# A change to a kernel

A Trainium2 kernel in Tile. Each change is traced through the code before it is run; then its result is given, and at the end why.

## The inputs

From the reference program:

~~~python
D_MODEL = 1024
BATCH = 1
SEQ = 256
DEPTH = 1
DEC_BATCH = 1
DEC_SEQ = 1024
PAST_LEN = 128
MIX_WIDTH = D_MODEL
ATTN_WIDTH = MIX_WIDTH // 2
CONV_WIDTH = MIX_WIDTH - ATTN_WIDTH
HEAD_DIM = 64
N_HEADS = ATTN_WIDTH // HEAD_DIM
DILATED_BRANCHES = ((128, 1), (512, 4), (2048, 16))
CONV_KERNEL = 31
D_FF = 2816
FFN_RESIDUAL_WEIGHT = 0.5
IN_PROJ_WIDTH = 3 * ATTN_WIDTH + 2 * CONV_WIDTH
RMS_EPS = 1e-6
LN_EPS = 1e-5
NEG_INF = -1e30
kernel_name = "hymba_longnet_conformer_encoder"
_drawn_inputs = setup_inputs
def setup_inputs(seed: int = 0) -> dict:
    key = jax.random.key(seed)
    ks = jax.random.split(key, 24)
    f32 = jnp.float32
    def nrm(k, shape, scale):
        return jax.random.normal(k, shape, f32) * scale
    def gain(k, n):
        return 1.0 + 0.1 * jax.random.normal(k, (DEPTH, n), f32)
    return {
        "x_prompt": jax.random.normal(ks[0], (BATCH, SEQ, D_MODEL), f32),
        "x_sample": jax.random.normal(ks[1], (DEC_BATCH, DEC_SEQ, D_MODEL), f32),
        "ffn1_pre_g": gain(ks[2], D_MODEL),
        "ffn1_w_gu": nrm(ks[3], (DEPTH, D_MODEL, 2 * D_FF), D_MODEL ** -0.5),
        "ffn1_w_down": nrm(ks[4], (DEPTH, D_FF, D_MODEL), D_FF ** -0.5),
        "ffn1_post_g": gain(ks[5], D_MODEL),
        "mix_pre_g": gain(ks[6], D_MODEL),
        "w_in": nrm(ks[7], (DEPTH, D_MODEL, IN_PROJ_WIDTH), D_MODEL ** -0.5),
        "conv_w": nrm(ks[8], (DEPTH, CONV_KERNEL, 1, CONV_WIDTH), CONV_KERNEL ** -0.5),
        "conv_b": nrm(ks[9], (DEPTH, CONV_WIDTH), 0.02),
        "conv_ln_g": gain(ks[10], CONV_WIDTH),
        "conv_ln_b": nrm(ks[11], (DEPTH, CONV_WIDTH), 0.02),
        "w_out": nrm(ks[12], (DEPTH, MIX_WIDTH, D_MODEL), MIX_WIDTH ** -0.5),
        "mix_post_g": gain(ks[13], D_MODEL),
        "ffn2_pre_g": gain(ks[14], D_MODEL),
        "ffn2_w_gu": nrm(ks[15], (DEPTH, D_MODEL, 2 * D_FF), D_MODEL ** -0.5),
        "ffn2_w_down": nrm(ks[16], (DEPTH, D_FF, D_MODEL), D_FF ** -0.5),
        "ffn2_post_g": gain(ks[17], D_MODEL),
        "final_g": gain(ks[18], D_MODEL),
    }
def setup_inputs(seed=0):
    import zlib
    import numpy as np
    out = dict(_drawn_inputs(seed))
    spreads = {}
    factors = {'conv_ln_b': 4.369}
    for name, (base, spread) in spreads.items():
        noise = np.random.default_rng([zlib.crc32(name.encode()), seed]).standard_normal(out[name].shape)
        drawn = base * np.exp(spread * noise) if base else spread * noise
        out[name] = __import__('jax').numpy.asarray(drawn.astype(out[name].dtype))
    for name, factor in factors.items():
        out[name] = (out[name] * factor).astype(out[name].dtype)
    return out
~~~

## The kernel

This version passes the check below. Parts that the changes do not touch are left out, as marked.

~~~python
from contextlib import ExitStack
import numpy as np
import concourse.bass as bass
import concourse.tile as tile
from concourse import mybir
from concourse.masks import make_identity
from concourse._compat import with_exitstack
F32 = mybir.dt.float32
F32R = mybir.dt.float32r
AF = mybir.ActivationFunctionType
OP = mybir.AluOpType
PSUM = bass.MemoryType.PSUM
DRAM = bass.MemoryType.DRAM
P = 128
D = 1024
KT = D // P
FF = 2816
NF = FF // P
NS = 1024
NPR = 256
NT = NS + NPR
NB = NT // P
TILES = ((0, 4), (4, 4), (8, 2))
AW = 512
NH = 8
HD = 64
CK = 31
PAD = CK // 2
NEG = -1e30
NV = 25
BGA, BGQ, BGV = 9, 4.4, 2.2
DV_G = (1, 4, 7)
def tables():
    p = np.arange(P)
    c, j = p // 32, p % 32
    n = np.arange(256)
    ks, kc, kj = n // 128, n // 32 % 4, n % 32
    ki = 32 * ks + kj - 16
    da = np.abs((4 * j + c)[:, None] - (4 * ki + kc)[None])
    near = (da <= 64) * 1
    x = np.arange(384)
    dr = np.abs(x[None] - 128 - p[:, None])
    cls = (dr <= 64) * 1 + (dr % 4 == 0) * 1
    pro = cls + (dr % 16 == 0) * 1
    s = 2.0 ** (-8.0 / NH)
    def tab(d, mult):
        return np.where(mult > 0, s * d - np.log(np.maximum(mult, 1)), -NEG)
    out = np.zeros((3, P, 768), np.float32)
    out[0, :, 0:384] = tab(4 * dr, cls)
    out[0, :, 384:768] = tab(dr, pro)
    for i, ok in enumerate((ki > -99, ki >= 0, ki < 32)):
        out[1, :, 256 * i:256 * i + 256] = tab(da, near * ok[None])
    out[2, :, 0:384] = 0.5 * np.log(np.maximum(cls, 1))
    out[2, :, 384:768] = 0.5 * np.log(np.maximum(pro, 1))
    return out
class Stream:
    def __init__(self, t, units, raw=None, ahead=2):
        self.t, self.units, self.rawp, self.ahead = t, units, raw, ahead
        self.raw, self.w, self.nl, self.nc = {}, {}, 0, 0
    def load_to(self, n):
        while self.nl < min(n, len(self.units)):
            src, shape, _ = self.units[self.nl]
            raw = (self.rawp or self.t.wp).tile([P, D], F32, name="raw", tag="raw", bufs=self.ahead)
            v = raw if len(shape) == 1 else raw.rearrange("p (a b) -> p a b", a=shape[0])
            self.t.nc.sync.dma_start(v, src)
            self.raw[self.nl] = raw
            self.nl += 1
    def conv_to(self, n):
        nc = self.t.nc
        while self.nc < min(n, len(self.units)):
            i = self.nc
            self.load_to(i + 1)
            raw = self.raw.pop(i)
            pool, tag = self.units[i][2] or (self.t.wp, "w")
            hi = pool.tile([P, D], F32R, name="whi", tag=tag)
            lo = pool.tile([P, D], F32R, name="wlo", tag=tag)
            nc.scalar.activation(hi, raw, AF.Copy)
            nc.vector.tensor_tensor(lo, raw, hi.bitcast(F32), op=OP.subtract)
            self.w[i] = hi, lo
            self.nc += 1
            self.load_to(i + 1 + self.ahead)
class Trunk:
    def __init__(self, tc, ctx, a):
        self.tc, self.nc, self.ctx, self.a = tc, tc.nc, ctx, a
        nc = self.nc
        self.const = ctx.enter_context(tc.tile_pool(name="const", bufs=1))
        self.ident = self.const.tile([P, P], F32, name="ident")
        make_identity(nc, self.ident)
        self.mhalf = self.const.tile([P, 1], F32, name="mhalf")
        nc.gpsimd.memset(self.mhalf, -0.5)
        self.zero = self.const.tile([P, 1], F32, name="zero")
        nc.gpsimd.memset(self.zero, 0.0)
        self.hp = ctx.enter_context(tc.tile_pool(name="hp", bufs=1))
        self.stp = ctx.enter_context(tc.tile_pool(name="stp", bufs=4))
        self.tp = ctx.enter_context(tc.tile_pool(name="tp", bufs=2))
        self.psg = ctx.enter_context(tc.tile_pool(name="psg", bufs=4, space=PSUM))
        self.psd = ctx.enter_context(tc.tile_pool(name="psd", bufs=2, space=PSUM))
        self.dp = ctx.enter_context(tc.tile_pool(name="dp", bufs=1, space=DRAM))
        self.hT = {}
        self.stages, self.live, self.ready, self.stale = (), [], [], set()
        self.bg = []
        self.mmn = 0
    def tmp(self, tag, shape=(P, D), dt=F32):
        return self.tp.tile(list(shape), dt, name=tag, tag=tag)
    def bank(self, name):
        return self.psg.tile([P, 512], F32, name=name, tag="g")
    def two_banks(self, name):
        return self.psd.tile([P, D], F32, name=name, tag="d")
    def background(self, us):
        while self.bg and us > 0:
            f, cost, _ = self.bg.pop(0)
            f()
            us -= cost
    def rows(self, prompt, sample, b):
        if b < 8:
            c, h = divmod(b, 2)
            return sample.rearrange("(i c) d -> c i d", c=4)[c, h * P:(h + 1) * P, :]
        return prompt[(b - 8) * P:(b - 7) * P, :]
    def new_hT(self, t):
        n = TILES[t][1] * P
        self.hT[t] = [self.hp.tile([P, KT, n], F32R, name=f"hT{t}{s}", tag=f"h{t}{s}") for s in "hl"]
    def mm3(self, out, lh, rh, first, last):
        mm = self.nc.tensor.matmul
        mm(out, lh[0], rh[0], start=first, stop=False)
        mm(out, lh[0], rh[1], start=False, stop=False)
        mm(out, lh[1], rh[0], start=False, stop=last)
    def rstd(self, src, junk, mul):
        nc = self.nc
        st = self.stp.tile([P, 2], F32, name="st", tag="st", bufs=8)
        nc.scalar.activation(junk, src, AF.Square, scale=D ** -0.5 / mul, accum_out=st[:, 0:1])
        nc.gpsimd.tensor_scalar(st[:, 0:1], st[:, 0:1], 1e-6 / (mul * mul), None, op0=OP.add)
        nc.gpsimd.tensor_tensor(st[:, 1:2], st[:, 0:1], self.mhalf, op=OP.pow)
        return st[:, 1:2]
    def scaled(self, out, x, r, g):
        self.nc.vector.scalar_tensor_tensor(out, x, r, g, op0=OP.mult, op1=OP.mult)
    def to_hT(self, b, src):
        nc = self.nc
        t = min(b // 4, 2)
        if b == TILES[t][0]:
            self.new_hT(t)
        o = (b - TILES[t][0]) * P
        for i in range(2):
            ps = self.bank("psT").rearrange("p (k m) -> p k m", k=4)
            for k in range(4):
                nc.tensor.transpose(ps[:, k], src[:, (4 * i + k) * P:(4 * i + k + 1) * P], self.ident)
            hi, lo = (z[:, 4 * i:4 * i + 4, o:o + P] for z in self.hT[t])
            nc.scalar.activation(hi, ps, AF.Copy)
            nc.vector.tensor_tensor(lo, ps, hi.bitcast(F32), op=OP.subtract)
    def gain(self, name):
        g = self.tmp("g")
        self.nc.sync.dma_start(g, self.a[name].to_broadcast([P, D]))
        return g
    def chain(self, src, xrows, mul, gpost, gnext, spill=None, out=None, inplace=True):
        nc = self.nc
        V = {}
        n = [0]
        def junk():
            n[0] += 1
            return self.tmp("x" if out is not None and n[0] % 2 else "tmp")
        def s1(b):
            x = self.tmp("x") if out is None else self.wp.tile([P, D], F32, name="xr", tag="w")
            tmp = junk()
            nc.sync.dma_start(x, xrows(b))
            V[b] = x, tmp, self.rstd(src(b), tmp, mul)
        def s2(b):
            x, tmp, r = V[b]
            y = src(b) if inplace else tmp
            self.scaled(y, src(b), r, gpost)
            if inplace:
                (nc.gpsimd if out is None or b in (0, 1, 2, 4, 6) else nc.vector).tensor_tensor(y, y, x, op=OP.add)
            else:
                nc.gpsimd.tensor_tensor(x, x, y, op=OP.add)
                y = x
            V[b] = y
        def s3(b):
            y = V[b]
            if spill is not None:
                nc.sync.dma_start(spill[b * P:(b + 1) * P, :], y)
            tmp = junk()
            V[b] = y, tmp, self.rstd(y, tmp, 1.0)
        def s4(b):
            y, tmp, r = V[b]
            if out is not None:
                self.scaled(y, y, r, gnext)
                nc.sync.dma_start(out(b), y)
                V.pop(b)
            else:
                self.scaled(tmp, y, r, gnext)
                V[b] = tmp
        def s5(b):
            if out is None:
                self.to_hT(b, V.pop(b))
        return s1, s2, s3, s4, s5
    def step(self):
        for i in range(len(self.live)):
            b, k = self.live[i]
            self.stages[k](b)
            self.live[i] = (b, k + 1)
        self.live = [(b, k) for b, k in self.live if k < len(self.stages)]
        if self.ready:
            b = self.ready.pop(0)
            self.stages[0](b)
            if len(self.stages) > 1:
                self.live.append((b, 1))
    def ensure(self, t):
        r = range(TILES[t][0], sum(TILES[t]))
        while any(b in r for b, _ in self.live) or any(b in r for b in self.ready):
            self.step()
    def finish(self):
        while self.live or self.ready:
            self.step()
    def first(self, y, gname):
        nc = self.nc
        g = []
        V = {}
        def load(b0, b1):
            for b in range(b0, b1):
                nc.sync.dma_start(y[b], self.rows(self.a["x_prompt"], self.a["x_sample"], b))
        def s1(b):
            V[b] = self.rstd(y[b], self.tmp("tmp" if b % 2 else "x"), 1.0)
        def s2(b):
            self.scaled(y[b], y[b], V.pop(b), g[0])
        def s3(b):
            self.to_hT(b, y[b])
        load(0, 2)
        g.append(self.gain(gname))
        load(2, 4)
        return load, (s1, s2, s3)
    def ffn_units(self, w_gu, w_down):
        wgu = w_gu.rearrange("(k p) f -> p k f", p=P)
        units = []
        for f in range(NF):
            units.append((wgu[:, :, f * P:(f + 1) * P], (KT, P), None))
            units.append((wgu[:, :, FF + f * P:FF + (f + 1) * P], (KT, P), None))
            units.append((w_down[f * P:(f + 1) * P, :], (D,), None))
        return units
    def ffn(self, pool, S, base, y, done, prep=None, order=(0, 1, 2)):
        nc = self.nc
        act = {}
        def gu(f, t):
            n = TILES[t][1] * P
            if f == 0:
                self.ensure(t)
            hh, hl = self.hT[t]
            ps = []
            for s in range(2):
                o = self.bank("psgu")
                wh, wl = (z.rearrange("p (k m) -> p k m", k=KT) for z in S.w[base + 3 * f + s])
                for c0 in range(0, n, 256 if f == 0 else n):
                    c = slice(c0, c0 + 256 if f == 0 else n)
                    for k in range(KT):
                        self.mm3(o[:, c], (wh[:, k], wl[:, k]), (hh[:, k, c], hl[:, k, c]), k == 0, k == KT - 1)
                ps.append(o)
                if s == 0 or t < 2:
                    self.step()
            S.conv_to(base + 3 * f + 4 + t)
            tag = "c" if t == 2 else ""
            s = pool.tile([P, 512], F32, name="sg", tag="sg", bufs=1)
            if f == NF - 1:
                tag = ""
            if f == NF - 1 and t == 0:
                ah, al = self.tmp("x", (P, n), F32R), self.tmp("tmp", (P, n), F32R)
            else:
                ah = pool.tile([P, n], F32R, name="ah", tag="ah" + tag, bufs=1 if tag else 2)
                al = pool.tile([P, n], F32R, name="al", tag="al" + tag, bufs=1 if tag else 2)
            nc.scalar.activation(s[:, :n], ps[0][:, :n], AF.Silu)
            nc.vector.tensor_tensor(s[:, :n], s[:, :n], ps[1][:, :n], op=OP.mult)
            nc.scalar.activation(ah, s[:, :n], AF.Copy)
            nc.vector.tensor_tensor(al, s[:, :n], ah.bitcast(F32), op=OP.subtract)
            act[f, t] = ah, al
        def dn(f, t):
            dh, dl = S.w[base + 3 * f + 2]
            ah, al = act.pop((f, t))
            b0, nb = TILES[t]
            for j in range(nb):
                o = self.two_banks("psd")
                bl = slice(j * P, (j + 1) * P)
                for h in range(2):
                    c = slice(h * 512, (h + 1) * 512)
                    self.mm3(o[:, c], (ah[:, bl], al[:, bl]), (dh[:, c], dl[:, c]), True, True)
                yb = y[b0 + j]
                if f == 0:
                    nc.scalar.activation(yb, o, AF.Copy)
                else:
                    nc.vector.tensor_tensor(yb, yb, o, op=OP.add)
        def dn2(f, t):
            d = [S.w[base + 3 * g + 2] for g in (f - 1, f)]
            x = [act.pop((g, t)) for g in (f - 1, f)]
            b0, nb = TILES[t]
            for j0 in range(0, nb, 2):
                o = [self.two_banks("psd") for _ in range(2)]
                for i in range(2):
                    for j in range(2):
                        bl = slice((j0 + j) * P, (j0 + j + 1) * P)
                        for h in range(2):
                            c = slice(h * 512, (h + 1) * 512)
                            self.mm3(o[j][:, c], (x[i][0][:, bl], x[i][1][:, bl]), (d[i][0][:, c], d[i][1][:, c]), i == 0, i == 1)
                for j in range(2):
                    self.step()
                    nc.vector.tensor_tensor(y[b0 + j0 + j], y[b0 + j0 + j], o[j], op=OP.add)
        L = NF - 1
        for f in range(L):
            if f == 3 and prep:
                prep()
            if f == 0 and order[0] == 2:
                for t in order:
                    gu(0, t)
                dn(0, 0)
                dn(0, 1)
                continue
            gu(f, 0)
            if f:
                dn(f - 1, 2)
            gu(f, 1)
            if f < L - 1:
                dn(f, 0)
            gu(f, 2)
            if f < L - 1:
                dn(f, 1)
        for t in range(3):
            gu(L, t)
            dn2(L, t)
            done(t)
    def w_in_units(self):
        w = self.a["w_in"].rearrange("(k p) f -> p k f", p=P)
        col = lambda c: (w[:, :, c:c + P], (KT, P), None)
        ab = lambda j: [col(3 * AW + j * P), col(4 * AW + j * P)]
        qk = lambda j: [col(j * P), col(AW + j * P)]
        vs = [(w[:, 2 * i:2 * i + 2, 2 * AW:3 * AW], (2, AW), None) for i in range(4)]
        return ab(0) + ab(1) + qk(0) + ab(2) + qk(1) + ab(3) + vs + qk(2) + qk(3)
    def w_in(self, pool, conv_pool, S, base, qd, kd, vd, cv):
        nc = self.nc
        NG = NT + 4 * PAD
        glu, cc = {}, []
        def mm_cols(o, u, t):
            n = TILES[t][1] * P
            hh, hl = self.hT[t]
            wh, wl = (z.rearrange("p (k m) -> p k m", k=KT) for z in S.w[base + u])
            for k in range(KT):
                self.mm3(o[:, :n], (wh[:, k], wl[:, k]), (hh[:, k, :n], hl[:, k, :n]), k == 0, k == KT - 1)
            return o[:, :n]
        U_AB, U_V, U_QK = (0, 2, 6, 10), 12, (4, 8, 16, 18)
        def glu_tile(j, t):
            n = TILES[t][1] * P
            self.ensure(t)
            while t == 0 and any(c == j - 2 for _, _, c in self.bg):
                self.background(0.1)
            if t == 0:
                glu[j] = pool.tile([P, NG], F32, name="glu", tag="glu", bufs=2)
                g = glu[j]
                nc.gpsimd.memset(g[:, 0:PAD], 0.0)
                nc.gpsimd.memset(g[:, PAD + NS:3 * PAD + NS], 0.0)
                nc.gpsimd.memset(g[:, NG - PAD:NG], 0.0)
# ... lines 354 to 358 left out
            s = pool.tile([P, 512], F32, name="sig", tag="sig", bufs=1)[:, :n]
# ... lines 360 to 368 left out
        def conv(j):
            if j == 0:
                self.finish()
                cc.append(conv_pool().tile([P, 4, NT], F32, name="cacc"))
# ... lines 373 to 376 left out
            V = {}
            def start():
                V["acc"] = self.two_banks("acc")
                nc.scalar.activation(c[:, 0:NS], gs(CK - 1), AF.Identity, scale=w(CK - 1), bias=cv[:, j, CK:CK + 1])
                nc.scalar.activation(c[:, NS:], gp(0), AF.Identity, scale=w(0), bias=cv[:, j, CK:CK + 1])
                nc.vector.tensor_scalar(V["acc"], gs(0), w(0), None, op0=OP.mult)
            def tap(k):
                nc.vector.scalar_tensor_tensor(V["acc"], gs(k), w(k), V["acc"], op0=OP.mult, op1=OP.add)
            def side(k):
                z = self.tmp("g")
                nc.scalar.activation(z, gs(k), AF.Copy, scale=w(k))
                nc.gpsimd.tensor_tensor(c[:, 0:NS], c[:, 0:NS], z, op=OP.add)
            def side4(ks):
                z = self.tmp("g", (P, 4, NPR))
                for i, k in enumerate(ks):
                    nc.scalar.activation(z[:, i], gp(k), AF.Copy, scale=w(k))
                for i in range(len(ks)):
                    nc.gpsimd.tensor_tensor(c[:, NS:], c[:, NS:], z[:, i], op=OP.add)
            def end():
                nc.vector.tensor_tensor(c[:, 0:NS], c[:, 0:NS], V["acc"], op=OP.add)
# ... lines 397 to 404 left out
        def norm_a(i, V):
            x = self.tmp("g", (P, 2, AW))
            V[i] = x
            for z in range(2):
# ... lines 409 to 411 left out
                st = self.stp.tile([P, 12], F32, name="bn", tag="bn")
# ... lines 413 to 417 left out
        def norm_b(i, V):
            x = V.pop(i)
            pt = self.two_banks("psnT").rearrange("p (j n) -> p j n", j=4)
            for j in range(4):
                for z in range(2):
                    nc.tensor.transpose(pt[:, j, z * P:(z + 1) * P], x[:, z, j * P:(j + 1) * P], self.ident)
            for j in range(4):
                nc.scalar.activation(cc[0][:, j, 2 * i * P:(2 * i + 2) * P], pt[:, j], AF.Silu,
                                     scale=cv[:, j, CK + 1:CK + 2], bias=cv[:, j, CK + 2:CK + 3])
        def qk_tile(j, isk, t):
            n = TILES[t][1] * P
            ps = mm_cols(self.bank("psqk"), U_QK[j] + isk, t)
            s = self.tmp("x", (P, 2, 512), F32R)[:, :, :n]
            sc = 1.0 if isk else -HD ** -0.5
            nc.scalar.activation(s[:, 0], ps, AF.Copy, scale=sc)
            nc.vector.scalar_tensor_tensor(s[:, 1], ps, sc, s[:, 0].bitcast(F32), op0=OP.mult, op1=OP.subtract)
            dst = (kd if isk else qd)[:, j * P:(j + 1) * P, TILES[t][0] * P:TILES[t][0] * P + n]
            nc.sync.dma_start(dst.rearrange("s f t -> f s t"), s.bitcast(F32))
# ... lines 436 to 446 left out
        def qk_all(j):
            for isk in range(2):
                for t in range(3):
                    qk_tile(j, isk, t)
                    if t == 1:
                        S.conv_to(base + U_QK[j] + isk + 3)
                    self.background(BGQ if t < 2 else BGQ / 2)
        def glu_all(j):
            for t in range(3):
                glu_tile(j, t)
                S.conv_to(base + U_AB[j] + 3 + min(t, 1))
                self.background(BGA if t < 2 else BGA / 2)
# ... lines 459 to 468 left out
        V = {}
# ... lines 470 to 499 left out
    def attn(self, qk, pool, rpool, qd, kd, vd, after):
        nc = self.nc
        mm = nc.tensor.matmul
        H = {}
        KW = 288
        bufs = []
        for i in range(2):
            q = qk[i].tile([P, NT], F32R, name=f"q{i}")
            qb = qk[i].tile([P, NS], F32R, name=f"qb{i}")
            k = [qk[i].tile([P, 5, KW], F32R, name=f"k{z}{i}") for z in "HL"]
            v = pool.tile([P, 19, P], F32, name=f"v{i}")
# ... lines 511 to 515 left out
        tab, half = [self.tmp("g", (P, 768)) for _ in range(2)], pool.tile([P, 768], F32, name="half")
# ... lines 517 to 529 left out
        def load_v(h):
            o = h % 2 * HD
            v = bufs[h % 2][3][:, :, o:o + HD]
            vh = vd[:, :, h * HD:(h + 1) * HD]
            for c in range(5):
                nc.sync.dma_start(v[:, 2 * c:2 * c + 2, :], vh[c, 16:272, :].rearrange("(b p) d -> p b d", p=P))
            for c in range(4):
                nc.sync.dma_start(v[c * 32:(c + 1) * 32, 10:19, :], vh[c].rearrange("(j i) d -> i j d", i=32))
        def next_tab(h, g):
            if h + 1 == NH:
                return
            if g == 4:
                nc.vector.scalar_tensor_tensor(tab[0], tab[0], 0.5, half, op0=OP.mult, op1=OP.subtract)
            elif g == 8:
                nc.gpsimd.tensor_scalar(tab[1], tab[1], 0.5, None, op0=OP.mult)
        def qk_group(h, g):
            d = H[h]
            if g == 0:
                d["st"] = self.stp.tile([P, 36], F32, name="ast", tag="ast", bufs=3)
                d["P"] = {}
            ps = self.bank("pss").rearrange("p (u n) -> p u n", u=2)
            pt = rpool.tile([P, 2, 256], F32, name="pr", tag="pr", bufs=8)
# ... lines 552 to 577 left out
        def exp_group(h, g):
            d = H[h]
            for u in (2 * g, 2 * g + 1):
                nc.scalar.activation(d["P"][u], d["P"][u], AF.Exp, bias=d["st"][:, 2 * u:2 * u + 1], scale=-1.0,
                                     accum_out=d["st"][:, 2 * u + 1:2 * u + 2])
            next_tab(h, g)
            if g == 8 and h + 2 < NH:
                load_qk(h + 2)
        def prompt_norm(h):
            d = H[h]
            nc.vector.reciprocal(d["st"][:, 17:21:2], d["st"][:, 17:21:2])
            for u in (8, 9):
                nc.vector.tensor_scalar(d["P"][u], d["P"][u], d["st"][:, 2 * u + 1:2 * u + 2], None, op0=OP.mult)
        def merge1(h):
# ... lines 592 to 595 left out
            sb = pool.tile([36, P], F32, name="asb", tag="asb", bufs=2)
            nc.scalar.activation(sb, ps[:36, :P], AF.Copy)
            sd = self.dp.tile([36, P], F32, name=f"sd{h}")
            nc.sync.dma_start(sd, sb)
            z = pool.tile([32, 4, 32], F32, name="az", tag="az", bufs=2)
# ... lines 601 to 604 left out
        def merge2(h):
            d = H[h]
            z = d["z"]
            y = pool.tile([32, 4, 32], F32, name="ay", tag="ay", bufs=2)
            v = nc.vector
            v.tensor_tensor(y[:, 3, :], z[:, 0, :], z[:, 2, :], op=OP.min)
            for i in range(2):
                v.tensor_tensor(y[:, i, :], y[:, 3, :], z[:, 2 * i, :], op=OP.subtract)
            d["y"] = y
        def merge3(h):
            nc.scalar.activation(H[h]["y"][:, 0:2, :], H[h]["y"][:, 0:2, :], AF.Exp)
        def merge4(h):
# ... lines 617 to 624 left out
            fd = self.dp.tile([2, NS], F32, name=f"fd{h}")
# ... lines 626 to 633 left out
        def evac(g, ps):
            pT = rpool.tile([P, 512], F32, name="pT", tag="pT", bufs=4)
            if g in DV_G:
                nc.vector.tensor_copy(pT, ps)
            else:
                nc.scalar.activation(pT, ps, AF.Copy)
            return pT
        def tr(ps, c0, x):
            nc.tensor.transpose(ps[:, c0:c0 + P], x, self.ident)
        def band(h, j, side):
            return H[h]["P"][10 + j - side][:, side * P:(side + 1) * P]
        GROUPS = ["c0", "c1", "c2", "c3", "pr", (2, 4), (6, 0, 8), (1, 3), (5, 7)]
        def t_group(h, g):
# ... lines 647 to 662 left out
            d["T", g] = evac(g, ps)
        def pv(out, d, blk, T, c0, n, first, last):
            mm(out, d["v"][:, blk, :], T[:, c0:c0 + n], start=bool(first), stop=bool(last))
        def pv_group(h, g):
            d = H[h]
            T = d.pop(("T", g))
            kt, odd = divmod(h, 2)
            if g < 4:
# ... lines 671 to 675 left out
                if g == 3 and odd:
                    d["t"] = [pool.tile([P, NS], F32, name="to", tag="to", bufs=2) if h % 4 == 1 else self.tmp("tmp") for _ in range(2)]
# ... lines 678 to 690 left out
                def two(j, c0):
                    a, z = (j - 1) * P, (j + 1) * P
                    if j == 4:
                        pv(oa[:, a:a + P], d, 10 + j, T, c0, P, False, False)
                        pv(oa[:, a + P:z], d, 10 + j, T, c0 + P, P, not odd, False)
                    else:
                        pv(oa[:, a:z], d, 10 + j, T, c0, 256, not odd and j == 2, odd and j in (3, 7))
# ... lines 698 to 707 left out
        def combine1(h):
            d = H[h]
            if h % 2:
                for t, f in zip(d["t"], d["F"][::-1]):
                    nc.gpsimd.tensor_tensor(t, t, f, op=OP.mult)
# ... lines 713 to 728 left out
        def at(i):
            return seq[i] if 0 <= i < len(seq) else (-1, -1)
        for i in range(len(seq) + LAG + LAG2 + 11):
            def when(k, g, f):
                h, gg = at(i - k)
                if gg == g and h >= 0:
                    f(h)
# ... lines 736 to 755 left out
            when(10, 8, combine1)
    def w_out(self, S, base, stages, new_hT):
        nc = self.nc
        ps = {}
        def half(b, ks):
            t = min(b // 4, 2)
            bl = slice((b - TILES[t][0]) * P, (b - TILES[t][0] + 1) * P)
            hh, hl = self.mix[t]
            if b not in ps:
                ps[b] = self.two_banks("pso")
            for k in ks:
                wh, wl = S.w[base + (k + 4) % 8]
                for h in range(2):
                    c = slice(h * 512, (h + 1) * 512)
                    self.mm3(ps[b][:, c], (hh[:, k, bl], hl[:, k, bl]), (wh[:, c], wl[:, c]), k == 4, k == 3)
        self.pso = ps
        return half
def run(self):
    nc, tc, a = self.nc, self.tc, self.a
    x2d = self.dp.tile([NT, D], F32, name="x2d")
    x3d = self.dp.tile([NT, D], F32, name="x3d")
    qd = self.dp.tile([2, AW, NT], F32, name="qd")
    kd = self.dp.tile([2, AW, NT], F32, name="kd")
    vd = self.dp.tile([5, 288, AW], F32, name="vd")
    xin = lambda b: self.rows(a["x_prompt"], a["x_sample"], b)
    cv = self.const.tile([P, 4, CK + 3], F32, name="cv")
    def pool_(name, **kw):
        m = tc.tile_pool(name=name, reuse_waits="tile", **{"bufs": 1, **kw})
        p = m.__enter__()
        return p, lambda: m.__exit__(None, None, None)
    wp, wp_x = pool_("wp", bufs=10, side="right")
    self.wp = wp
    units = self.ffn_units(a["ffn1_w_gu"], a["ffn1_w_down"])
    b_in = len(units)
    units += self.w_in_units()
    S = Stream(self, units)
    fy, fy_x = pool_("fy")
    fa, fa_x = pool_("fa", side="right")
    y = [fy.tile([P, D], F32, name=f"y{b}") for b in range(NB)]
    load, self.stages = self.first(y, "ffn1_pre_g")
    self.ready = list(range(NB))
    S.load_to(2)
    load(4, NB)
    for _ in range(4):
        self.step()
    S.conv_to(1)
    self.ensure(0)
    S.conv_to(2)
    gp = self.gain("ffn1_post_g")
    gn = self.gain("mix_pre_g")
    def done1(t):
        if t == 0:
            self.stages = self.chain(lambda b: y[b], xin, 0.5, gp, gn, spill=x2d)
        self.ready += range(TILES[t][0], sum(TILES[t]))
    def prep():
        z = self.tmp("tmp", (16, AW))
        nc.gpsimd.memset(z, 0.0)
        for o in (0, 272):
            for c in range(4):
                nc.sync.dma_start(vd[c, o:o + 16, :], z)
        cw = self.tmp("tmp", (CK + 3, AW))
        nc.sync.dma_start(cw[0:CK], a["conv_w"][0, :, 0, :])
        for i, n in enumerate(("conv_b", "conv_ln_g", "conv_ln_b")):
            nc.sync.dma_start(cw[CK + i:CK + i + 1], a[n])
        ps = self.bank("pscv")
        for j in range(4):
            nc.tensor.transpose(ps[:, j * (CK + 3):(j + 1) * (CK + 3)], cw[:, j * P:(j + 1) * P], self.ident[:CK + 3, :CK + 3])
        nc.vector.tensor_copy(cv.rearrange("p j k -> p (j k)"), ps[:, 0:4 * (CK + 3)])
    self.ffn(fa, S, 0, y, done1, prep)
    fa_x()
    wg, wg_x = pool_("wg", side="right")
    L = {}
    def conv_pool():
        fy_x()
        L["qk"], L["qk_x"] = pool_("qk0")
        L["wc"], L["wc_x"] = pool_("wc")
        return L["wc"]
    cacc = self.w_in(wg, conv_pool, S, b_in, qd, kd, vd, cv)
    wg_x()
    wp_x()
# ... lines 836 to 839 left out
    L["wc_x"]()
    pool, pa_x = pool_("att", side="right")
    rpool, pr_x = pool_("attr", side="right")
    qk1, qk1_x = pool_("qk1", side="right")
    W = {}
    def open1():
        L["qk_x"]()
        p, W["x1"] = pool_("wo1")
        W["S"] = Stream(self, [[a["w_out"][k * P:(k + 1) * P, :], (D,), None] for k in (4, 5, 6, 7, 0, 1, 2, 3)], p, 3)
        W["S"].load_to(3)
    def open2():
        qk1_x()
        p, W["x2"] = pool_("wo2", bufs=8)
        for i in range(4):
            W["S"].units[i][2] = p, "wo"
        W["S"].conv_to(3)
    self.attn((L["qk"], qk1), pool, rpool, qd, kd, vd, {(6, 8): open1, (7, 8): open2})
    pr_x()
    pa_x()
    self.wp, wp_x = pool_("wp2", bufs=10, side="right")
    S = W["S"]
    S2 = Stream(self, self.ffn_units(a["ffn2_w_gu"], a["ffn2_w_down"]))
    S2.load_to(2)
    gp = self.gain("mix_post_g")
    gn = self.gain("ffn2_pre_g")
    half = self.w_out(S, 0, None, None)
    s1, s2, s3, s4, s5 = self.chain(lambda b: self.pso[b], lambda b: x2d[b * P:(b + 1) * P, :], 1.0, gp, gn, spill=x3d, inplace=False)
    self.stages = (lambda b: (s1(b), s2(b)), lambda b: (s3(b), s4(b)), s5)
    S.conv_to(8)
    half(8, range(4, 8))
    half(9, range(4, 8))
    for b in (8, 9, 0, 1, 2, 3, 4, 5, 6, 7):
        if b < 8:
            half(b, range(4, 8))
        half(b, range(4))
        self.ready.append(b)
        self.step()
    W["x2"]()
    W["x1"]()
    fy, fy_x = pool_("fy2")
    fa, fa_x = pool_("fa2", side="right")
    y = [fy.tile([P, D], F32, name=f"yy{b}") for b in range(NB)]
    S2.conv_to(2)
    def done2(t):
        if t == 0:
            gp = self.gain("ffn2_post_g")
            gn = self.gain("final_g")
            self.stages = self.chain(lambda b: y[b], lambda b: x3d[b * P:(b + 1) * P, :], 0.5, gp, gn,
                                     out=lambda b: self.rows(a["out_0"], a["out_1"], b))
        self.ready += range(TILES[t][0], sum(TILES[t]))
    self.ffn(fa, S2, 0, y, done2, order=(2, 0, 1))
    self.finish()
    fa_x()
    fy_x()
    wp_x()
Trunk.run = run
_INS = ["x_prompt", "x_sample", "ffn1_pre_g", "ffn1_w_gu", "ffn1_w_down", "ffn1_post_g", "mix_pre_g", "w_in", "conv_w",
        "conv_b", "conv_ln_g", "conv_ln_b", "w_out", "mix_post_g", "ffn2_pre_g", "ffn2_w_gu", "ffn2_w_down",
        "ffn2_post_g", "final_g"]
_OUTS = [((1, NPR, D), "float32"), ((1, NS, D), "float32")]
def kernel(**inputs):
    import concourse.bacc as bacc
    from concourse.bass_utils import run_bass_kernel_spmd
    nc = bacc.Bacc("TRN2", target_bir_lowering=False, num_devices=1)
    arrays, a = {}, {}
    for name in _INS + ["tab"]:
        v = tables() if name == "tab" else np.ascontiguousarray(inputs[name])
        arrays[f"in_{name}_dram"] = v
        a[name] = nc.dram_tensor(f"in_{name}_dram", v.shape, mybir.dt.from_np(v.dtype), kind="ExternalInput").ap()
    for i, (shape, dtype) in enumerate(_OUTS):
        a[f"out_{i}"] = nc.dram_tensor(f"out_{i}_dram", shape, mybir.dt.from_np(np.dtype(dtype)), kind="ExternalOutput").ap()
    for n in ("x_prompt", "x_sample", "ffn1_w_gu", "ffn1_w_down", "w_in", "w_out", "ffn2_w_gu", "ffn2_w_down", "out_0", "out_1"):
        a[n] = a[n][0]
    with tile.TileContext(nc, schedule_with_timeline_sim=True) as tc, ExitStack() as ctx:
        Trunk(tc, ctx, a).run()
    r = run_bass_kernel_spmd(nc, [arrays], core_ids=[0])
    return tuple(r.results[0][f"out_{i}_dram"] for i in range(len(_OUTS)))
~~~

## The check

Each version is built for the chip and then run in the instruction-level simulator with its race detector on. The run must end, and the outputs must be finite and agree with the reference within bounds. A version can fail by a data race, a semaphore race, a deadlock, NaN or inf, wrong values, a read of memory that it has not written, or a refusal by the build. The simulator fills memory that was never written with NaN and refuses most reads of bytes that still belong to an earlier tile. Tile gives a tile its slot at its first write; tiles of one tag take their slots in the order in which the code first writes them, while other ready work may be reordered; a deadlock over slots is found when the kernel is built.

## Change 1, to the kernel above

~~~diff
--- before.py
+++ after.py
@@ -30,6 +30,8 @@
 NV = 25
 BGA, BGQ, BGV = 9, 4.4, 2.2
 DV_G = (1, 4, 7)
+HT = NT // 2
+ORDER = (1, 5, 6, 3, 7, 2, 4)
 def tables():
     p = np.arange(P)
     c, j = p // 32, p % 32
@@ -57,8 +59,9 @@
     def __init__(self, t, units, raw=None, ahead=2):
         self.t, self.units, self.rawp, self.ahead = t, units, raw, ahead
         self.raw, self.w, self.nl, self.nc = {}, {}, 0, 0
+        self.limit = len(units)
     def load_to(self, n):
-        while self.nl < min(n, len(self.units)):
+        while self.nl < min(n, self.limit):
             src, shape, _ = self.units[self.nl]
             raw = (self.rawp or self.t.wp).tile([P, D], F32, name="raw", tag="raw", bufs=self.ahead)
             v = raw if len(shape) == 1 else raw.rearrange("p (a b) -> p a b", a=shape[0])
@@ -119,11 +122,11 @@
     def new_hT(self, t):
         n = TILES[t][1] * P
         self.hT[t] = [self.hp.tile([P, KT, n], F32R, name=f"hT{t}{s}", tag=f"h{t}{s}") for s in "hl"]
-    def mm3(self, out, lh, rh, first, last):
+    def mm3(self, out, lh, rh, first, last, more=False):
         mm = self.nc.tensor.matmul
-        mm(out, lh[0], rh[0], start=first, stop=False)
-        mm(out, lh[0], rh[1], start=False, stop=False)
-        mm(out, lh[1], rh[0], start=False, stop=last)
+        mm(out, lh[0], rh[0], start=first, stop=False, skip_group_check=more)
+        mm(out, lh[0], rh[1], start=False, stop=False, skip_group_check=more)
+        mm(out, lh[1], rh[0], start=False, stop=last, skip_group_check=more)
     def rstd(self, src, junk, mul):
         nc = self.nc
         st = self.stp.tile([P, 2], F32, name="st", tag="st", bufs=8)
@@ -226,17 +229,16 @@
         g.append(self.gain(gname))
         load(2, 4)
         return load, (s1, s2, s3)
-    def ffn_units(self, w_gu, w_down):
+    def ffn_units(self, w_gu):
         wgu = w_gu.rearrange("(k p) f -> p k f", p=P)
         units = []
         for f in range(NF):
             units.append((wgu[:, :, f * P:(f + 1) * P], (KT, P), None))
             units.append((wgu[:, :, FF + f * P:FF + (f + 1) * P], (KT, P), None))
-            units.append((w_down[f * P:(f + 1) * P, :], (D,), None))
         return units
-    def ffn(self, pool, S, base, y, done, prep=None, order=(0, 1, 2)):
-        nc = self.nc
-        act = {}
+    def ffn_gu(self, pool, S, base, ad, prep=None, first=(0, 1, 2), pre=lambda: None):
+        nc = self.nc
+        A = {}
         def gu(f, t):
             n = TILES[t][1] * P
             if f == 0:
@@ -245,7 +247,7 @@
             ps = []
             for s in range(2):
                 o = self.bank("psgu")
-                wh, wl = (z.rearrange("p (k m) -> p k m", k=KT) for z in S.w[base + 3 * f + s])
+                wh, wl = (z.rearrange("p (k m) -> p k m", k=KT) for z in S.w[base + 2 * f + s])
                 for c0 in range(0, n, 256 if f == 0 else n):
                     c = slice(c0, c0 + 256 if f == 0 else n)
                     for k in range(KT):
@@ -253,74 +255,139 @@
                 ps.append(o)
                 if s == 0 or t < 2:
                     self.step()
-            S.conv_to(base + 3 * f + 4 + t)
-            tag = "c" if t == 2 else ""
-            s = pool.tile([P, 512], F32, name="sg", tag="sg", bufs=1)
-            if f == NF - 1:
-                tag = ""
-            if f == NF - 1 and t == 0:
-                ah, al = self.tmp("x", (P, n), F32R), self.tmp("tmp", (P, n), F32R)
+            if f not in A:
+                A[f] = pool.tile([P, 2, HT], F32, name="af", tag=f"af{f % 2}")
+            if t < 2:
+                out, g, u = A[f][:, t, 0:512], ps[0], ps[1]
             else:
-                ah = pool.tile([P, n], F32R, name="ah", tag="ah" + tag, bufs=1 if tag else 2)
-                al = pool.tile([P, n], F32R, name="al", tag="al" + tag, bufs=1 if tag else 2)
-            nc.scalar.activation(s[:, :n], ps[0][:, :n], AF.Silu)
-            nc.vector.tensor_tensor(s[:, :n], s[:, :n], ps[1][:, :n], op=OP.mult)
-            nc.scalar.activation(ah, s[:, :n], AF.Copy)
-            nc.vector.tensor_tensor(al, s[:, :n], ah.bitcast(F32), op=OP.subtract)
-            act[f, t] = ah, al
-        def dn(f, t):
-            dh, dl = S.w[base + 3 * f + 2]
-            ah, al = act.pop((f, t))
-            b0, nb = TILES[t]
-            for j in range(nb):
-                o = self.two_banks("psd")
-                bl = slice(j * P, (j + 1) * P)
-                for h in range(2):
-                    c = slice(h * 512, (h + 1) * 512)
-                    self.mm3(o[:, c], (ah[:, bl], al[:, bl]), (dh[:, c], dl[:, c]), True, True)
-                yb = y[b0 + j]
-                if f == 0:
-                    nc.scalar.activation(yb, o, AF.Copy)
-                else:
-                    nc.vector.tensor_tensor(yb, yb, o, op=OP.add)
-        def dn2(f, t):
-            d = [S.w[base + 3 * g + 2] for g in (f - 1, f)]
-            x = [act.pop((g, t)) for g in (f - 1, f)]
-            b0, nb = TILES[t]
-            for j0 in range(0, nb, 2):
-                o = [self.two_banks("psd") for _ in range(2)]
-                for i in range(2):
-                    for j in range(2):
-                        bl = slice((j0 + j) * P, (j0 + j + 1) * P)
-                        for h in range(2):
-                            c = slice(h * 512, (h + 1) * 512)
-                            self.mm3(o[j][:, c], (x[i][0][:, bl], x[i][1][:, bl]), (d[i][0][:, c], d[i][1][:, c]), i == 0, i == 1)
-                for j in range(2):
-                    self.step()
-                    nc.vector.tensor_tensor(y[b0 + j0 + j], y[b0 + j0 + j], o[j], op=OP.add)
-        L = NF - 1
-        for f in range(L):
+                out = A[f][:, :, 512:HT]
+                g, u = (z[:, :n].rearrange("p (a b) -> p a b", a=2) for z in ps)
+            nc.scalar.activation(out, g, AF.Silu)
+            nc.vector.tensor_tensor(out, out, u, op=OP.mult)
+        def combos(p):
+            a, b = A.pop(2 * p), A.pop(2 * p + 1)
+            S_ = {k: pool.tile([P, HT], F32, name=f"as{k}", tag=f"as{k}") for k in (5, 6, 7, 3)}
+            tt = nc.gpsimd.tensor_tensor
+            tt(S_[5], a[:, 1], b[:, 1], op=OP.add)
+            tt(S_[6], S_[5], a[:, 0], op=OP.subtract)
+            tt(S_[7], a[:, 0], a[:, 1], op=OP.subtract)
+            tt(S_[3], b[:, 0], S_[6], op=OP.subtract)
+            S_ |= {1: a[:, 0], 2: b[:, 0], 4: b[:, 1]}
+            for i, k in enumerate(ORDER):
+                nc.sync.dma_start(ad[p, i], S_[k])
+        for f in range(NF):
             if f == 3 and prep:
                 prep()
-            if f == 0 and order[0] == 2:
-                for t in order:
-                    gu(0, t)
-                dn(0, 0)
-                dn(0, 1)
-                continue
-            gu(f, 0)
-            if f:
-                dn(f - 1, 2)
-            gu(f, 1)
-            if f < L - 1:
-                dn(f, 0)
-            gu(f, 2)
-            if f < L - 1:
-                dn(f, 1)
-        for t in range(3):
-            gu(L, t)
-            dn2(L, t)
-            done(t)
+            order = first if f == 0 else (2, 0, 1) if f == NF - 1 else (0, 1, 2)
+            for i, t in enumerate(order):
+                gu(f, t)
+                if f < NF - 1 or base + 2 * NF < len(S.units):
+                    S.conv_to(min(base + 2 * f + 3 + (i > 0), base + 2 * NF))
+                if f == NF - 1:
+                    pre(i)
+            if f % 2:
+                combos(f // 2)
+    def down_w(self, w_down, place):
+        nc = self.nc
+        W, st = {}, {"n": 0, "raw": {}}
+        def load(p):
+            if p < NF // 2 and p not in st["raw"]:
+                st["raw"][p] = []
+                for z in range(2):
+                    raw = self.wp.tile([P, D], F32, name="raw", tag="raw", bufs=2)
+                    nc.sync.dma_start(raw, w_down[(2 * p + z) * P:(2 * p + z + 1) * P, :])
+                    st["raw"][p].append(raw)
+        def to(n):
+            while st["n"] < min(n, 7 * (NF // 2)):
+                p, i = divmod(st["n"], 7)
+                load(p)
+                a, b = st["raw"][p]
+                a0, a1, b0, b1 = a[:, 0:512], a[:, 512:], b[:, 0:512], b[:, 512:]
+                k = ORDER[i]
+                new = {5: (a0, a1, a0), 6: (a0, b1, a0), 7: (a1, b1, a1), 4: (a0, b0, a0)}.get(k)
+                if new:
+                    nc.gpsimd.tensor_tensor(new[0], new[1], new[2], op=OP.subtract)
+                src = new[0] if new else {1: a0, 3: b1, 2: b0}[k]
+                hl = place(p, i)
+                nc.scalar.activation(hl[:, 0], src, AF.Copy)
+                (nc.gpsimd if i in (1, 4) else nc.vector).tensor_tensor(hl[:, 1], src, hl[:, 0].bitcast(F32), op=OP.subtract)
+                W[p, i] = hl
+                st["n"] += 1
+                if i == 6:
+                    load(p + 1)
+        return W, to, load
+    def ffn_down(self, y, ad, segs, dw, apl, done, last=lambda i: None):
+        nc = self.nc
+        W, wto, _ = dw
+        units, p0 = [], 0
+        for si, n in enumerate(segs):
+            for g in ((0, 1), (2, 3), (4,)):
+                units.append((si, p0, n, g))
+            p0 += n
+        st = {"l": 0, "c": 0}
+        raws, X = {}, {}
+        def a_load(n):
+            while st["l"] < min(n, 7 * len(units)):
+                u, i = divmod(st["l"], 7)
+                si, p, m, g = units[u]
+                c = len(g) * P
+                r = apl(si, i, "raw")[:, 0:m * c].rearrange("p (q c) -> p q c", q=m)
+                nc.sync.dma_start(r, ad[p:p + m, i, :, g[0] * P:g[0] * P + c].rearrange("q p c -> p q c"))
+                raws[u, i] = r
+                st["l"] += 1
+        def a_conv(n):
+            while st["c"] < min(n, 7 * len(units)):
+                u, i = divmod(st["c"], 7)
+                a_load(st["c"] + 1)
+                si, p, m, g = units[u]
+                c = len(g) * P
+                r = raws.pop((u, i))
+                hl = apl(si, i, "hl")
+                h, l = (hl[:, z, 0:m * c].rearrange("p (q c) -> p q c", q=m) for z in range(2))
+                nc.scalar.activation(h, r, AF.Copy)
+                nc.vector.tensor_tensor(l, r, h.bitcast(F32), op=OP.subtract)
+                X[u, i] = h, l
+                st["c"] += 1
+                a_load(st["c"] + 4)
+        self.pre_down = lambda: a_conv(2)
+        def go():
+            for u, (si, p, m, g) in enumerate(units):
+                A = self.two_banks("psA")
+                banks = {}
+                for i, k in enumerate(ORDER):
+                    a_conv(7 * u + i + 1)
+                    wto(7 * p + 7 * (m - 1) + i + 1)
+                    h, l = X.pop((u, i))
+                    for z in range(len(g)):
+                        if k in (1, 6, 7, 4):
+                            o = A[:, z * 512:(z + 1) * 512]
+                        else:
+                            if k != 3:
+                                banks[z] = self.bank("psB")
+                            o = banks[z]
+                        for q in range(m):
+                            w = W[p + q, i]
+                            s = slice(z * P, (z + 1) * P)
+                            self.mm3(o, (h[:, q, s], l[:, q, s]), (w[:, 0], w[:, 1]), q == 0 and k in (1, 5, 2), q == m - 1, k in (6, 7, 4, 3))
+                        if u >= 3 * (len(segs) - 1):
+                            self.step()
+                        b = (g[z], g[z] + 4) if g[z] < 4 else (8, 9)
+                        r, c = {1: (0, 0), 2: (0, 0), 6: (0, 1), 3: (0, 1), 5: (1, 1), 7: (1, 1), 4: (1, 0)}[k]
+                        yy = y[b[r]][:, c * 512:(c + 1) * 512]
+                        if si == 0 and k in (1, 6, 5, 4):
+                            nc.scalar.activation(yy, o, AF.Copy)
+                        else:
+                            nc.vector.tensor_tensor(yy, yy, o, op=OP.add)
+                    a_conv(7 * u + i + 4)
+                    if len(g) > 1:
+                        wto(7 * p + min(7 * m, 7 * (m - 1) + i + 4))
+                    elif si + 1 < len(segs):
+                        wto(7 * (p + m) + min(7 * segs[si + 1], i + 4))
+                    else:
+                        last(i)
+                if si == len(segs) - 1:
+                    done([b for z in g for b in ((z, z + 4) if z < 4 else (8, 9))])
+        return go
     def w_in_units(self):
         w = self.a["w_in"].rearrange("(k p) f -> p k f", p=P)
         col = lambda c: (w[:, :, c:c + P], (KT, P), None)
@@ -785,28 +852,58 @@
         return p, lambda: m.__exit__(None, None, None)
     wp, wp_x = pool_("wp", bufs=10, side="right")
     self.wp = wp
-    units = self.ffn_units(a["ffn1_w_gu"], a["ffn1_w_down"])
+    units = self.ffn_units(a["ffn1_w_gu"])
     b_in = len(units)
     units += self.w_in_units()
     S = Stream(self, units)
-    fy, fy_x = pool_("fy")
-    fa, fa_x = pool_("fa", side="right")
-    y = [fy.tile([P, D], F32, name=f"y{b}") for b in range(NB)]
+    ad = self.dp.tile([NF // 2, 7, P, HT], F32, name="ad")
+    ad2 = self.dp.tile([NF // 2, 7, P, HT], F32, name="ad2")
+    def places(small):
+        sup = {}
+        def part(tag, i, shape, dt, k):
+            if i % 4 == 0:
+                sup[tag] = self.hp.tile([P, 4, *shape], dt, name=f"{tag}s", tag=tag)
+            return sup[tag][:, i % 4]
+        def wplace(in_wp):
+            def place(p, i):
+                if in_wp(p):
+                    return self.wp.tile([P, 2, 512], F32R, name="wd", tag="w")
+                return part("h1h" if i < 4 else "h1l", i, (2, 512), F32R, 4)
+            return place
+        def apl(si, i, what):
+            if small and si == small[0]:
+                if what == "raw":
+                    return small[1].tile([P, 256], F32, name="ar", tag="ar", bufs=2)
+                return small[1].tile([P, 2, 256], F32R, name="ahl", tag="ahl", bufs=5)
+            if what == "raw":
+                return part("h2h" if i < 4 else "h2l", i, (512,), F32, 4)
+            return part("h0h" if i < 4 else "h0l", i, (2, 512), F32R, 4)
+        return wplace, apl
+    def in_wp(segs):
+        out, p = {}, 0
+        for n in segs:
+            for q in range(n):
+                out[p] = q == 0
+                p += 1
+        return lambda p: out[p]
+    fr, fr_x = pool_("fr")
+    fo, fo_x = pool_("fo", side="right")
+    y = [fr.tile([P, D], F32, name=f"x{b}", tag="row", bufs=6) for b in range(4)]
     load, self.stages = self.first(y, "ffn1_pre_g")
     self.ready = list(range(NB))
     S.load_to(2)
-    load(4, NB)
+    def load_row(b):
+        y.append(fr.tile([P, D], F32, name=f"x{b}", tag="row", bufs=6))
+        load(b, b + 1)
+    load_row(4)
+    load_row(5)
+    st = self.stages
+    self.stages = (st[0], st[1], lambda b: (st[2](b), load_row(b + 6) if b + 6 < NB else None))
     for _ in range(4):
         self.step()
     S.conv_to(1)
     self.ensure(0)
     S.conv_to(2)
-    gp = self.gain("ffn1_post_g")
-    gn = self.gain("mix_pre_g")
-    def done1(t):
-        if t == 0:
-            self.stages = self.chain(lambda b: y[b], xin, 0.5, gp, gn, spill=x2d)
-        self.ready += range(TILES[t][0], sum(TILES[t]))
     def prep():
         z = self.tmp("tmp", (16, AW))
         nc.gpsimd.memset(z, 0.0)
@@ -821,8 +918,38 @@
         for j in range(4):
             nc.tensor.transpose(ps[:, j * (CK + 3):(j + 1) * (CK + 3)], cw[:, j * P:(j + 1) * P], self.ident[:CK + 3, :CK + 3])
         nc.vector.tensor_copy(cv.rearrange("p j k -> p (j k)"), ps[:, 0:4 * (CK + 3)])
-    self.ffn(fa, S, 0, y, done1, prep)
-    fa_x()
+    segs = (1, 2, 2, 2, 2, 1, 1)
+    small = []
+    wpl, apl = places(small)
+    dw = self.down_w(a["ffn1_w_down"], wpl(in_wp(segs)))
+    y1 = []
+    G = {}
+    def done1(bs):
+        if not G:
+            G["g"] = self.gain("ffn1_post_g"), self.gain("mix_pre_g")
+            self.stages = self.chain(lambda b: y1[b], xin, 0.5, *G["g"], spill=x2d)
+        self.ready += bs
+    def last(i):
+        S.limit = len(units)
+        S.load_to(b_in + 2)
+        if i > 3:
+            S.conv_to(b_in + i - 3)
+    S.limit = b_in
+    down = self.ffn_down(y1, ad, segs, dw, apl, done1, last)
+    def pre(i):
+        dw[1](4 if i == 0 else 6)
+        if i == 2:
+            self.pre_down()
+    self.ffn_gu(fo, S, 0, ad, prep, pre=pre)
+    fo_x()
+    fr_x()
+    fy, fy_x = pool_("fy")
+    fs, fs_x = pool_("fs", side="right")
+    y1 += [fy.tile([P, D], F32, name=f"y{b}") for b in range(NB)]
+    small += [len(segs) - 1, fs]
+    y = y1
+    down()
+    fs_x()
     wg, wg_x = pool_("wg", side="right")
     L = {}
     def conv_pool():
@@ -858,7 +985,7 @@
     pa_x()
     self.wp, wp_x = pool_("wp2", bufs=10, side="right")
     S = W["S"]
-    S2 = Stream(self, self.ffn_units(a["ffn2_w_gu"], a["ffn2_w_down"]))
+    S2 = Stream(self, self.ffn_units(a["ffn2_w_gu"]))
     S2.load_to(2)
     gp = self.gain("mix_post_g")
     gn = self.gain("ffn2_pre_g")
@@ -876,20 +1003,30 @@
         self.step()
     W["x2"]()
     W["x1"]()
+    fo, fo_x = pool_("fo2", side="right")
+    S2.conv_to(2)
+    segs2 = (1, 2, 2, 2, 2, 2)
+    wpl, apl = places(None)
+    dw2 = self.down_w(a["ffn2_w_down"], wpl(in_wp(segs2)))
+    y2 = []
+    G2 = {}
+    def done2(bs):
+        if not G2:
+            G2["g"] = self.gain("ffn2_post_g"), self.gain("final_g")
+            self.stages = self.chain(lambda b: y2[b], lambda b: x3d[b * P:(b + 1) * P, :], 0.5, *G2["g"],
+                                     out=lambda b: self.rows(a["out_0"], a["out_1"], b))
+        self.ready += bs
+    down = self.ffn_down(y2, ad2, segs2, dw2, apl, done2)
+    def pre2(i):
+        dw2[1](4 if i == 0 else 6)
+        if i == 2:
+            self.pre_down()
+    self.ffn_gu(fo, S2, 0, ad2, first=(2, 0, 1), pre=pre2)
+    fo_x()
     fy, fy_x = pool_("fy2")
-    fa, fa_x = pool_("fa2", side="right")
-    y = [fy.tile([P, D], F32, name=f"yy{b}") for b in range(NB)]
-    S2.conv_to(2)
-    def done2(t):
-        if t == 0:
-            gp = self.gain("ffn2_post_g")
-            gn = self.gain("final_g")
-            self.stages = self.chain(lambda b: y[b], lambda b: x3d[b * P:(b + 1) * P, :], 0.5, gp, gn,
-                                     out=lambda b: self.rows(a["out_0"], a["out_1"], b))
-        self.ready += range(TILES[t][0], sum(TILES[t]))
-    self.ffn(fa, S2, 0, y, done2, order=(2, 0, 1))
+    y2 += [fy.tile([P, D], F32, name=f"yy{b}") for b in range(NB)]
+    down()
     self.finish()
-    fa_x()
     fy_x()
     wp_x()
 Trunk.run = run
~~~

### Trace

1. The diff, in order.
 - Constants: `HT` = 640 and `ORDER`.
 - `Stream.limit` caps `load_to`. `mm3` gains `more`, passed as `skip_group_check`.
 - `ffn_units` drops the down weights.
 - `ffn_gu` writes `af0/af1` and `as5/6/7/3`, and spills to DRAM `ad`.
 - `down_w` makes seven weight operands per pair of f (tags `raw`, `w`, `h1h/h1l`).
 - `ffn_down` loads and splits the activation operands (`h2*`, `h0*`, or `ar`, `ahl`), accumulates in `psA` and `psB`, and adds into `y`.
 - `run`: pools `fr`, `fo`, `fs`, `fo2`; rows through tag `row` with 6 buffers; new `done`, `pre`, `last`.

2. Are the seven products right? Let A11=a[:,0], A21=a[:,1], A12=b[:,0], A22=b[:,1]. `combos` gives S5=A21+A22, S6=S5-A11, S7=A11-A21, S3=A12-S6. For weights B11=a0, B12=a1, B21=b0, B22=b1:
 - k=5 makes a0=B12-B11.
 - k=6 makes a0=B22-a0=T2.
 - k=3 uses b1.
 - k=7 makes a1=B22-B12.
 - k=2 uses b0.
 - k=4 makes a0=B21-T2.
 
 Each overwrite follows the last use of the old value in `ORDER`, and Tile orders write after read. These are Winograd's factors, with the fourth negated.

3. Do the sums land correctly? Bank A holds P1, then P1+P6, then +P7, then +P4 (negated). Bank B holds P5, then P5+P3; a new bank holds P2.
 - (0,0) gets P1 and P2.
 - (0,1) gets P1+P6 and P5+P3.
 - (1,1) gets P5 and P1+P6+P7.
 - (1,0) gets P1+P6+P7+P4.
 
 All four match. With `si == 0` the first writers of the quadrants are k=1, 5, 6, 4, exactly the copy set, so no `y` byte is read unwritten.

4. Do the written-bits hold? `first` is `q == 0 and k in (1, 5, 2)`. For m=2, q=1 accumulates. Resuming at k=6 uses start=False, and the Trainium skill's PSUM page says a matmul without `first_mm` adds where the bit is set, that reads by other engines leave bits alone, and that a synchronised mid-group read is allowed. z=0 and z=1 use distinct 2 KiB banks of `psA`, so one start cannot clear the other. The intermediate read and the next accumulate touch one tile, which Tile serializes by bank.

5. Column mapping. t=0 and t=1 fill columns 0:512 of halves 0 and 1; t=2 gives [P,2,128] into 512:640 through `"p (a b) -> p a b"` on n=256. Group (0,1) reads columns 0:256, rows (0,4) and (1,5); group (4,) reads 512:640, rows (8,9). This agrees with `b = (g[z], g[z] + 4) if g[z] < 4 else (8, 9)`. The Silu product has one PSUM operand, `u`. GPSIMD operands in `combos` and `down_w` are all SBUF.

6. Row ring. Steps run s1(b) at step b+1 and s3(b) at step b+3. `load_row(6)` comes at step 3 and s1(6) at step 7; appends go 6,7,8,9, so list indices agree. Row 6 takes the slot of row 0, whose last reads are the transposes just issued. `y = y1` rebinds only after `ensure(2)` has consumed every row. Nothing remains open here.

7. `w` slots, 10. In `ffn_gu` after i=1, units 2f to 2f+3 hold 8. At f=21, units 42 and 43 hold 4 tiles and `dw[1](6)` adds 6, making 10. In the last unit of a segment, after i there remain 6-i current tiles plus min(7,i+4) next ones: i=0 gives 6+4=10, i=3 gives 3+7=10, i=4 gives 9. FFN1's `last`: i=4 leaves 2 plus 2; i=6 leaves 0 plus 6. It fits.

8. `h1` reuse. With two m=2 segments, i+4 reaches 8 at i=4, which opens a new `h1h` after the old indices 0..3 were used at i≤3. i=6 gives 10, still in `h1h`. `h1l` opens in the next segment's first unit, when old readers are all issued. Before that, `h1` held hT(1), read last by gu(21,1); pair 0 lies in `wp`, so `h1` is first taken later.

9. `h0`/`h2` reuse. `pre_down` runs after all three gu(21,·), and reads `ad[0]`, written at f=1, so the pending `combos(10)` is not needed. Conversion leads: end of i=4 reaches the next unit's index 0, opening `h0h` after indices 0..3 were consumed. Loads: with 4 converted, loads reach 8, opening `h2h` once its four raws are converted; with 8 converted they reach 12, opening `h2l` after indices 4..6. Both hold. Sizes: `[P,4,2,512]` is 16 KiB like hT0, and `[P,4,512]` is 8 KiB like hT2.

10. Can to_hT in FFN1's last segment overwrite live operands? Segment 6 takes activations from `ar`/`ahl` and weights from `wp` (m=1); segment 5 weights are in `wp` too. So h0, h1 and h2 have no later users. `done` order is 0,4,1,5,2,6,3,7,8,9, so `new_hT` runs at b=0, 4, 8 ahead of each tile's other rows. u=19 touches rows 2,6,3,7 while the chain works on 0,4,1,5; disjoint.

11. Does `ar` with 2 buffers deadlock when loads run four ahead? Load c+3 needs conversion c+1, which needs only load c+1, first written earlier. A blocked load does not hold up that conversion, since other ready work may pass. `ahl` has 5 slots; at most the current and three ahead are live. No cycle forms.

12. `raw` slots. Stream units reach 44 converted at f=20, so both slots free before `load(0)`. The next pair's raws are requested only after i=6 has converted the current. `last` asks for stream raws after all 77 weights are made. `S.limit = b_in` prevents earlier intrusion. Three w_in units get converted, the same number as before.

13. FFN2's final chain takes `xr` from tag `w`. Its last segment is (9,10): seven tiles in `wp`, the rest in `h1`; three slots stay open, and s2 of a row is called ahead of s1 of the next. It sends nothing to `to_hT`. Gains: two `g` slots, earlier gains finished by `ensure`.

14. Space. `fr` 24 KiB plus `fo` 10+10 = 44, against the former 40+12 = 52; `fy` 40 plus `fs` 2+10 = 52, equal. FFN2 needs 20, then 40. Exits respect each side's stack.

15. DRAM `ad` is a Tile tile, so its writes precede its reads; pair 10 is read last. Unprinted parts of `run` and `glu_tile` are not judged. Rounding grows slightly from fp32 sums with three-term splits. Forecast: a pass; the riskiest new access is hT(0) written over `h0h` during the last segment, closed by `if small and si == small[0]`.

Verdict before the run: it passes the check (chance of passing: 83 in 100).

### Result

The version passed the check. It also gave the right result on a Trainium2 chip.

## Why change 1 passed

A near version deadlocked:

~~~text
DeadlockException: Deadlock detected!
Tile x_6608 (needed by I-6610, InstDMACopy from kernel.py::165) is waiting for a slot of tag 'x' (without tag= or offset=, a tile's tag is its name) of pool 'tp' (bufs=2); all of that tag's slots are held by x_6570, x_6583.
Tile raw_4214 (needed by I-4215, InstDMACopy from kernel.py::297) is waiting for a slot of tag 'raw' (without tag= or offset=, a tile's tag is its name) of pool 'wp' (bufs=2); all of that tag's slots are held by raw_4049, raw_4107.
Tile h0hs_4441 (needed by I-4442, InstActivation from kernel.py::346) is waiting for a slot of tag 'h0h' of pool 'hp' (bufs=1); all of that tag's slots are held by h0hs_4345.
[cut]
~~~

From that version to this one (the hunks that bear on the fault; 3 others are left out):

~~~diff
--- before.py
+++ after.py
@@ -60,6 +60,7 @@
         self.t, self.units, self.rawp, self.ahead = t, units, raw, ahead
         self.raw, self.w, self.nl, self.nc = {}, {}, 0, 0
+        self.limit = len(units)
     def load_to(self, n):
-        while self.nl < min(n, len(self.units)):
+        while self.nl < min(n, self.limit):
             src, shape, _ = self.units[self.nl]
             raw = (self.rawp or self.t.wp).tile([P, D], F32, name="raw", tag="raw", bufs=self.ahead)
@@ -922,5 +930,11 @@
             self.stages = self.chain(lambda b: y1[b], xin, 0.5, *G["g"], spill=x2d)
         self.ready += bs
-    down = self.ffn_down(y1, ad, segs, dw, apl, done1)
+    def last(i):
+        S.limit = len(units)
+        S.load_to(b_in + 2)
+        if i > 3:
+            S.conv_to(b_in + i - 3)
+    S.limit = b_in
+    down = self.ffn_down(y1, ad, segs, dw, apl, done1, last)
     def pre(i):
         dw[1](4 if i == 0 else 6)
@@ -936,5 +950,4 @@
     y = y1
     down()
-    S.conv_to(b_in + 2)
     fs_x()
     wg, wg_x = pool_("wg", side="right")
~~~

The place most easily broken is tag `raw` in pool `wp`, two slots shared by two loaders: the weight stream and `load` in `down_w`. After each conversion `conv_to` calls `self.load_to(i + 1 + self.ahead)`. With `b_in` = 44, converting units 42 and 43 would therefore also load units 44 and 45, the first `w_in` units.

The near version had only `len(self.units)` as the bound, and converted those units first in `S.conv_to(b_in + 2)`, after `down()`. `dw[1](4)` asks for both `raw` slots earlier. The conversions of units 44 and 45 first write tiles of tag `w`, which by the code's order come after the down weights' tiles of that tag; so neither holder could be read, and the request could never be served. The message shows this: `raw_4214`, needed by an `InstDMACopy`, waits while `raw_4049` and `raw_4107` hold the tag; that these two are units 44 and 45 is likely, since it does not say so. The waits of `h0hs_4441` and `x_6608` are likely downstream, since without weights the down matmuls never run: they release no operands, and the sums to which the `x` rows are added never finish.

Here `S.limit = b_in` and `min(n, self.limit)` leave both slots free. `last` lifts the limit only in the last unit, when all 77 weights are converted. The rule, that a slot frees only after its tile's readers, comes from the message and the code. The chip run also gave the right result.

The trace in hindsight. The forecast was right. Step 12 decided it: stream units reach 44 converted at f=20, "`S.limit = b_in` prevents earlier intrusion", and `last` asks for stream raws only after 77 weights. It did not spell out that units 44 and 45 would otherwise hold both slots until after `down()`. The pass settles the slot doubts of steps 7 to 11 and 13 for the build, and the sums of steps 2 and 3 in value. Step 15 set the left-out parts of `run` and `glu_tile` aside.

To carry over. When a new loader shares a slot tag with a stream that prefetches, check what the stream's last conversion before the new phase loads ahead, and whether the reader of those tiles is coded only after the new loader's requests.
